# A change to a kernel

A Trainium2 kernel in raw Bass. Each change is traced through the code before it is run; then its result is given, and at the end why.

## The inputs

From the reference program:

~~~python
D_MODEL = 1024
BATCH = 1
SEQ = 256
DEPTH = 1
N_MIXERS = 2
N_ATTN_LAYERS = (DEPTH + N_MIXERS - 1) // N_MIXERS
N_FOURIER_LAYERS = DEPTH // N_MIXERS
N_DIFF_HEADS = 8
DIFF_HEAD_DIM = D_MODEL // N_DIFF_HEADS // 2
DIFF_V_DIM = 2 * DIFF_HEAD_DIM
Q_BLOCK = 128
N_FOURIER_GROUPS = 4
FOURIER_GROUP_DIM = D_MODEL // N_FOURIER_GROUPS
N_EXPERT_GROUPS = 4
EXPERTS_PER_GROUP = 4
N_EXPERTS = N_EXPERT_GROUPS * EXPERTS_PER_GROUP
EXPERT_TOP_K = 2
D_EXPERT = D_MODEL // 2
N_ADA = 6
ADA_INIT_SCALE = 0.5
EPS = 1e-6
N_ATTN_HEADS = 8
ATTN_HEAD_DIM = 64
KV_LATENT = 256
N_IDX_HEADS = 8
IDX_HEAD_DIM = 32
TOPK_MAX = 256
N_RWKV_HEADS = 8
RWKV_HEAD_DIM = 64
DECAY_LORA = 64
AAA_LORA = 64
GATE_LORA = 160
N_GROUPS = 4
EXPERTS_PER_GROUP_2 = 8
N_EXPERTS_2 = N_GROUPS * EXPERTS_PER_GROUP_2
D_EXPERT_2 = 512
TOP_K_EXPERTS = 2
NORM_EPS = 1e-6
GN_EPS = 64e-5
ATTN_W = N_ATTN_HEADS * ATTN_HEAD_DIM
RWKV_W = N_RWKV_HEADS * RWKV_HEAD_DIM
IDX_Q_W = N_IDX_HEADS * IDX_HEAD_DIM
def setup_inputs(seed=0):
    out = dict(first_inputs(seed))
    for name, value in second_inputs(seed + 1).items():
        if name != "x":
            out[name + "_2"] = value
    return out
def setup_inputs(seed=0):
    import zlib
    import numpy as np
    out = dict(_drawn_inputs(seed))
    spreads = {}
    factors = {'norm_mix': 6.666,
     'norm_ffn': 4.158,
     'attn_lam_q1': 3.155,
     'attn_lam_k1': 102.712,
     'attn_lam_q2': 6.639,
     'attn_lam_k2': 8.0,
     'attn_subln': 4.716,
     'router_group_b': 8.0,
     'router_expert_b': 7.964,
     'mix_norm_g_2': 4.313,
     'kv_norm_g_2': 28.621,
     'q_norm_g_2': 30.375,
     'k_norm_g_2': 32.938,
     'rwkv_w2_2': 5.41,
     'rwkv_a0_2': 7.459,
     'rwkv_k_k_2': 200.0,
     'rwkv_k_a_2': 8.0,
     'rwkv_ln_w_2': 200.0,
     'rwkv_ln_b_2': 197.439,
     'moe_norm_g_2': 14.388,
     'router_expert_bias_2': 32.474,
     'rwkv_w0_2': 2.686}
    for name, (base, spread) in spreads.items():
        noise = np.random.default_rng([zlib.crc32(name.encode()), seed]).standard_normal(out[name].shape)
        drawn = base * np.exp(spread * noise) if base else spread * noise
        out[name] = __import__('jax').numpy.asarray(drawn.astype(out[name].dtype))
    for name, factor in factors.items():
        out[name] = (out[name] * factor).astype(out[name].dtype)
    return out
~~~

## The kernel

This version passes the check below. Parts that the changes do not touch are left out, as marked.

~~~python
import math
from contextlib import ExitStack
import numpy as np
import concourse.bass as bass
from concourse import mybir
F32 = mybir.dt.float32
I32 = mybir.dt.int32
ALU = mybir.AluOpType
ACT = mybir.ActivationFunctionType
X = mybir.AxisListType.X
P = 128
S = 256
D = 1024
NT = S // P
KC = D // P
EPS = 1e-6
CELL = 4096
# ... lines 18 to 32 left out
def build(nc, inp, out, debug=None, until=99):
    ctx = ExitStack()
    with ctx:
# ... lines 36 to 38 left out
        def sem(name):
            if name not in sems:
                sems[name] = nc.alloc_semaphore(name)
            return sems[name]
        KEPT = {"v_chain", "p_chain", "ssq", "ms_done", "root", "x_ready", "x_new0", "xn_ready", "hT_psum", "hT_done_v",
                "hT_done_a", "modc_ready",
                "modc_psum", "g_psum", "g_out", "prio", "logits", "masked", "places", "g_shifted", "g_exp", "d12",
# ... lines 46 to 52 left out
        def chain(eng, name):
            count = [0]
            def step(ins):
                count[0] += 1
                ins.then_inc(sem(name), 1)
                eng.wait_ge(sem(name), count[0])
            return step
        v_step = chain(nc.vector, "v_chain")
        p_step = chain(nc.gpsimd, "p_chain")
        ring = sb("ring", 6 * CELL)
        side = sb("side", 2 * CELL)
        acc = sb("acc", 6 * D)
        tmp = sb("tmp", CELL)
        x_sb = sb("x_sb", NT * D)
        xn_sb = sb("xn_sb", NT * D)
        hT_sb = sb("hT_sb", KC * S)
        gate_rows = sb("gate_rows", 2 * D)
        ident = sb("ident", P)
        ones = sb("ones", P)
        before = sb("before", P)
# ... lines 73 to 77 left out
        cond = sb("cond", 2 * KC)
# ... lines 79 to 88 left out
        more = sb("more", 4096)
# ... lines 90 to 113 left out
        def load_perm(sp):
            vectors = (inp["norm_ffn"][0], inp["ada_b"][0, 3 * D:4 * D], inp["ada_b"][0, 4 * D:5 * D],
                       inp["moe_norm_g_2"][0], inp["ada_b_2"][0, 3 * D:4 * D], inp["ada_b_2"][0, 4 * D:5 * D])
            for i, src in enumerate(vectors):
                sp.dma_start(colsP[:, i * KC:(i + 1) * KC], src.rearrange("(p c) -> p c", c=KC)).then_inc(
                    sem("rows_loaded"), 16)
        lam_in = acc[:, 512:768].rearrange("p (v d) -> p v d", v=4)
# ... lines 121 to 124 left out
        def ada_source(w, m, kk):
            return w[2 * kk * P:(2 * kk + 2) * P, m * D:(m + 1) * D].rearrange("(k p) n -> p k n", p=P)
        def first_slot(i):
            if i < 4:
                return side[:, i * 2048:(i + 1) * 2048]
            at = (1 + (i - 4) // 2 * 2) * CELL + i % 2 * 2048
            return ring[:, at:at + 2048]
        def side_slot(i):
            return side[:, ada_turn(i) * 2048:(ada_turn(i) + 1) * 2048].rearrange("p (k n) -> p k n", k=2)
# ... lines 134 to 137 left out
        def load_ada(sp, pieces_):
            for i in pieces_:
                if ada_earlier(i):
                    sp.wait_ge(sem(f"ada_used{ada_turn(i)}"), ada_earlier(i))
                if i < FIRST_ADA:
                    sp.dma_start(first_slot(i), inp["ada_w"][0][i * P:(i + 1) * P, 0:2 * D]).then_inc(sem(f"ada_loaded{i}"), 16)
                else:
                    sp.dma_start(side_slot(i), ada_source(inp["ada_w"][0], i // 4, i % 4)).then_inc(
                        sem(f"ada_loaded{ada_turn(i)}"), 16)
        def ada_ready(eng, i):
            eng.wait_ge(sem(f"ada_loaded{ada_turn(i)}"), 16 * (ada_earlier(i) + 1))
        def ada_op(v, i, h):
            m, k = i // 4, 2 * (i % 4) + h
            a = acc[:, m * D:(m + 1) * D]
            w = side_slot(i)[:, h, :]
            s = cond[:, k:k + 1]
# ... lines 154 to 165 left out
        def ada2_at(k):
            return side[:, k % 2 * CELL:(k % 2 + 1) * CELL]
        def load_ada2(sp, k):
# ... lines 169 to 171 left out
            sp.dma_start(ada2_at(k), inp["ada_w_2"][0][k * P:(k + 1) * P, 2 * D:6 * D]).then_inc(sem(f"ada2_loaded{k % 2}"), 16)
        def ada2_ready(eng, k):
            eng.wait_ge(sem(f"ada2_loaded{k % 2}"), 16 * (k // 2 + 1))
        def sum_ada2_cols(v, k):
            ada2_ready(v, k)
            w, s = ada2_at(k)[:, D:3 * D], cond[:, KC + k:KC + k + 1]
# ... lines 178 to 183 left out
        def sum_ada2_rows(v, k):
            ada2_ready(v, k)
            w, s = ada2_at(k).rearrange("p (m n) -> p m n", m=4)[:, 0:4:3, :], cond[:, KC + k:KC + k + 1]
# ... lines 187 to 192 left out
        def load_gate_bias(sp, dst):
            for i, m in enumerate((2, 5)):
                sp.dma_start(dst[:, i * D:(i + 1) * D], inp["ada_b_2"][0:1, m * D:(m + 1) * D]).then_inc(sem("g2_bias"), 16)
# ... lines 196 to 202 left out
        def mod_columns2(pe, n, bank):
            vec = xn_sb[:, n * D:(n + 1) * D].rearrange("p (q c) -> p c q", c=KC)
# ... lines 205 to 207 left out
        def ada_wait(eng, n):
# ... lines 209 to 211 left out
            for slot, uses in last.items():
                eng.wait_ge(sem(f"ada_used{slot}"), uses)
        def ada_columns(pe, vecs, out_, name, chunks=None, perm=False):
            for n, m in enumerate(vecs):
                for j in range(KC):
                    if chunks is None or n * KC + j in chunks:
                        vec = acc[:, m * D:(m + 1) * D]
# ... lines 219 to 222 left out
        def vec_ready(eng, m):
            i = 4 * m + 3
            eng.wait_ge(sem(f"ada_used{ada_turn(i)}"), ada_earlier(i) + 1)
        def sum_first(pe, k):
            pe.wait_ge(sem(f"ada_loaded{k}"), 16)
            for j in range(4):
                last = pe.matmul(ps[1][32 * j:32 * j + 32, :], cond[:, k:k + 1].broadcast_to((P, 32)),
                                 first_slot(k)[:, j * 512:(j + 1) * 512], start=(k == 0), stop=(k == KC - 1))
            last.then_inc(sem(f"ada_used{k}"), 1)
        def ada_rows(pe, m, bank0, name):
            for n in range(2):
                last = pe.matmul(ps[bank0 + n][:, :], ones[:, :], acc[:, m * D + n * 512:m * D + (n + 1) * 512],
# ... lines 235 to 239 left out
        def rms_scalar(act, n, scr, ready, apart=False):
            def square(t):
                act.wait_ge(sem(ready[0]), ready[1 + t])
                act.activation(scr[:, t * D:(t + 1) * D], x3[:, t, :], ACT.Square,
# ... lines 244 to 255 left out
        def rms_vector(v, n, t, out3, weight=None, name="xn_ready", perm=False):
            v.wait_ge(sem("ssq"), NT * n + t + 1)
            v.tensor_scalar(small[:, 10 + t:11 + t], small[:, 8 + t:9 + t], 1.0 / D, EPS, ALU.mult, ALU.add).then_inc(
# ... lines 259 to 295 left out
        def hT_wait(eng, n, c=KC - 1):
            eng.wait_ge(sem("hT_done_v"), 4 * n + len([x for x in HT_VECTOR if x <= c]))
            a = len([x for x in HT_SCALAR if x <= c])
            if 4 * n + a:
                eng.wait_ge(sem("hT_done_a"), 4 * n + a)
# ... lines 301 to 331 left out
        def load_attn(sp, cells):
            for i in cells:
                sp.dma_start(cell(i), w_cols(inp["attn_w_in"][0], i * 512, (i + 1) * 512)).then_inc(
                    sem(f"m1_loaded{i}"), 16)
        MOE = [[inp["expert_w_gate"][0], inp["expert_w_up"][0], inp["expert_w_down"][0]],
               [inp["expert_w_gate_2"][0], inp["expert_w_up_2"][0], inp["expert_w_down_2"][0]]]
# ... lines 338 to 344 left out
        rows_0 = acc[:, 0:512]
        N_ROWS_B = len(ROWS_B) + 6
        def start_sync(sp):
            for i, name in enumerate(("c", "c_2")):
                sp.dma_start(rowsC[8 * i:8 * i + 8, :], inp[name].rearrange("a (r n) -> (a r) n", n=P)).then_inc(
                    sem("c_loaded"), 16)
            load_ada(sp, range(1))
            sp.dma_start(x3, inp["x"][0].rearrange("(t p) d -> p t d", p=P)).then_inc(sem("x_loaded"), 16)
            load_ada(sp, range(1, 4))
            sp.wait_ge(sem("rows_zero"), 1)
            for name, n in ROWS_A:
                sp.dma_start(rowsA[stA[name]:stA[name] + n, :], inp[name].rearrange("a n -> (a n)").rearrange("(r n) -> r n", n=P)).then_inc(
# ... lines 357 to 359 left out
            for name, n in ROWS_B:
                src = inp[name]
# ... lines 362 to 364 left out
            for i, name in enumerate(("q_norm_g_2", "k_norm_g_2")):
                for h in range(2):
                    sp.dma_start(rowsB[nB + i:nB + i + 1, h * 64:(h + 1) * 64], inp[name]).then_inc(
                        sem("rowsB_loaded"), 16)
            mu = inp["rwkv_mu_2"].rearrange("a n -> (a n)")
# ... lines 370 to 374 left out
            for i, name in enumerate(("attn_lam_q1", "attn_lam_k1", "attn_lam_q2", "attn_lam_k2")):
                sp.dma_start(lam_in[:, i, :], inp[name][0:1, :].broadcast_to((P, 64))).then_inc(
# ... lines 377 to 393 left out
        def start_tensor(pe):
# ... lines 395 to 397 left out
            pe.wait_ge(sem("cond"), 1)
# ... lines 399 to 412 left out
        def start_scalar(act):
            act.wait_ge(sem("c_psum"), 1)
            act.activation(cond[:, :], ps[2][:, 0:16], ACT.Sigmoid).then_inc(sem("sig_c"), 1)
# ... lines 416 to 418 left out
        def start_vector(v):
            v.wait_ge(sem("sig_c"), 1)
            v.tensor_tensor(cond[:, :], cond[:, :], ps[2][:, 0:16], ALU.mult).then_inc(sem("cond"), 1)
# ... lines 422 to 431 left out
        sS = acc[:, 0:1536].rearrange("p (b n) -> p b n", b=3)
        aT = acc[:, 1536:2048].rearrange("p (b n) -> p b n", b=2)
        o_heads = side[:, 6144:8192]
# ... lines 435 to 462 left out
        def gate_add(v, i, bank0):
            v.wait_ge(sem("gb_loaded"), 32)
            v.wait_ge(sem("g_psum"), i + 1)
# ... lines 466 to 469 left out
        if True:
            def attention_sync(sp):
# ... lines 472 to 478 left out
                for i, m in enumerate((2, 5)):
                    sp.dma_start(g_b[:, i, :], inp["ada_b"][0:1, m * D:(m + 1) * D].broadcast_to((P, D))).then_inc(
# ... lines 481 to 483 left out
                sp.dma_start(cell(4), w_cols(inp["attn_w_out"][0], 0, 512)).then_inc(sem("wo1_loaded0"), 16)
                load_expert(sp, 0, (0, 2))
                sp.wait_ge(sem("v_psum"), H)
                sp.dma_start(cell(5), w_cols(inp["attn_w_out"][0], 512, 1024)).then_inc(sem("wo1_loaded1"), 16)
# ... lines 488 to 493 left out
            def attention_tensor(pe):
# ... lines 495 to 578 left out
                ada_rows(pe, 2, 6, "g_psum")
# ... lines 580 to 690 left out
                            ada_op(v, *todo.pop(0))
                    if h == 0:
                        cols_b()
                    if h:
                        first(a)
                        if h < H:
                            fill(1)
                        first(b)
                        if h == 1:
                            lam_final()
                        second(a)
                        second(b)
                        if h == H:
                            gate_add(v, 0, 6)
                            norm_heads(v, 0, slice(0, H - 1))
                        fill(2)
                        third(a)
                        fill(2)
                        third(b)
                    fill(2 * 3)
        NG = 4
        def clear_router(pool, k, ne):
            pool.memset(router_w(ne), 0.0).then_inc(sem("router_clear"), 1)
        def load_router(sp, k, wg, we, bg, be):
            ne = be.shape[1]
            rw = router_w(ne)
            sp.wait_ge(sem("router_clear"), k + 1)
            sp.dma_start(rw[:, :, 0:NG], wg.rearrange("(p c) g -> p c g", p=P)).then_inc(sem(f"router{k}"), 16)
            sp.dma_start(rw[:, :, NG:NG + ne], we.rearrange("(p c) g -> p c g", p=P)).then_inc(sem(f"router{k}"), 16)
            if bg is not None:
                sp.dma_start(tmp[:, 2560:2560 + NG], bg.broadcast_to((P, NG))).then_inc(sem(f"router{k}"), 16)
            sp.dma_start(tmp[:, 2560 + NG:2560 + NG + ne], be.broadcast_to((P, ne))).then_inc(sem(f"router{k}"), 16)
        oT = hT
        def residual(v, g, i, name):
            t, n = g // 2, g % 2
            v.wait_ge(sem(name), g + 1)
            y = tmp[:, g * 512:(g + 1) * 512]
            v_step(v.tensor_tensor(y, ps[g][:, :], g_b[:, i, n * 512:(n + 1) * 512], ALU.mult))
            xs = x3[:, t, n * 512:(n + 1) * 512]
            v.tensor_tensor(xs, xs, y, ALU.add).then_inc(sem(name + "_x"), 1)
        OT_STEPS = ((4, 5), (6,), (0, 1), (2, 3), (7,))
        OT_ORDER = [c for step in OT_STEPS for c in step]
        OT_SCALAR = (2, 3, 4, 5)
# ... lines 734 to 739 stand in the diff
            pool.wait_ge(sem("att_scores"), U)
            clear_router(pool, 0, 16)
            pool.wait_ge(sem("o_sq"), U)
            router_pick(pool, 16)
        def output_tensor(pe):
            pe.wait_ge(sem("g_out"), 1)
            for n, step in enumerate(OT_STEPS):
                if n == 0:
                    pe.wait_ge(sem("o_normed"), 1)
                if step == (0, 1):
                    pe.wait_ge(sem("att_o"), U)
                if step == (7,):
                    pe.wait_ge(sem("o_normed"), 2)
                    pe.wait_ge(sem("oT_done_v"), 1)
                for c in step:
                    for t in range(NT):
                        o = (c % 2) * S + t * P
                        last = pe.transpose(ps[4 + c // 2][:, o:o + P], o3[:, t, c * P:(c + 1) * P], ident[:, :])
                last.then_inc(sem("oT_psum"), 1)
            pe.wait_ge(sem("att_biased"), U)
            for g in range(4):
                t, n = g // 2, g % 2
                if g == 1:
                    pe.wait_ge(sem("modc_ready"), 2)
                if t == 0:
                    pe.wait_ge(sem(f"wo1_loaded{n}"), 16)
                for i, c in enumerate(OT_ORDER):
                    if g == 0:
                        done = [x for x in OT_ORDER[:i + 1] if (x in OT_SCALAR) == (c in OT_SCALAR)]
                        pe.wait_ge(sem("oT_done_a" if c in OT_SCALAR else "oT_done_v"), len(done))
                    last = pe.matmul(ps[g][:, :], oT[:, c, t * P:(t + 1) * P], cell(4 + n)[:, c, :],
                                     start=(i == 0), stop=(i == KC - 1))
                last.then_inc(sem("y1"), 1)
                if g == 2:
                    hT_tensor(pe, 1, 0)
            hT_tensor(pe, 1, 1)
            pe.wait_ge(sem("modc_ready"), 2)
            router_tensor(pe, 0, 16)
            vec_ready(pe, 5)
            pe.wait_ge(sem("y1_x"), 4)
            ada_rows(pe, 5, 2, "g_psum")
        def output_scalar(act):
            for step in OT_STEPS:
# ... lines 783 to 809 left out
        QUAD_TABLES = [acc[:, i * NT * Q_TAB:(i + 1) * NT * Q_TAB].rearrange("p (t n) -> p t n", t=NT) for i in range(3)]
        GROUP_AT = (4, 0, 2)
        def group(g):
            s_ = g % 4
            return ring[:, GROUP_AT[s_] * CELL:(GROUP_AT[s_] + 2) * CELL] if s_ < 3 else side[:, :]
        def opening(quad):
            return isinstance(quad, int) and quad == 0
        def load_group(sp, quad, g):
            j, half = g % 6 // 2, g % 2
            if j < 2 and not opening(quad):
                two = MOE[1][j][bass.ds(4 * quad + 2 * half, 2), :, :].rearrange("e (p c) n -> p e (c n)", p=P)
                sp.dma_start(group(g).rearrange("p (e m) -> p e m", e=2), two).then_inc(sem(f"q_loaded{g % 4}"), 16)
                return
            w = MOE[1][j][bass.ds(4 * quad, 4), :, :].rearrange("e (p c) n -> p e (c n)", p=P)
# ... lines 824 to 830 left out
        def spare(e):
            if e > 2:
                return more[:, (e - 3) * 2048:(e - 2) * 2048]
            return acc[:, 2048 + e * 2048:4096 + e * 2048] if e < 2 else tmp[:, 1792:3840]
# ... lines 835 to 851 left out
        def quad_slots(v, out_, tab, col):
            pos = QUAD_TABLES[0]
            for e in range(4):
                es = slice(e * QSLOTS, (e + 1) * QSLOTS)
                for t in range(NT):
                    p1, m1 = [a[:, t, col + e:col + e + 1] if isinstance(col, int) else a[:, t, bass.ds(col + e, 1)]
# ... lines 858 to 868 left out
        def route(k, ne, has_bg):
# ... lines 870 to 895 left out
            if True:
                def route_pool(pool):
                    pool.iota(prio, pattern=[[-1, 8]], base=8, channel_multiplier=0,
                              allow_small_or_imprecise_dtypes=True).then_inc(sem("prio"), 1)
                    pool.memset(acc[:, 0:2 * D], 0.0).then_inc(sem("ada2_cleared"), 1)
# ... lines 901 to 913 left out
                def route_vector(v):
# ... lines 915 to 977 left out
                    v.tensor_scalar(rounds_i[:, :], rf[:, 0:1], 1.0, None, ALU.add).then_inc(sem(f"rounds{k}"), 1)
                    pair_slots(v, tmp[:, 1280:1536], pos, gate).then_inc(sem(f"oh_done{k}"), 1)
            return route_pool, route_tensor, route_scalar, route_vector
        def experts_quads(afterwards):
# ... lines 982 to 991 left out
            def count_rounds(eng):
                eng.wait_ge(sem("rounds"), 1)
                return eng.value_load(rounds_i[0:1, 0:1], min_val=1, max_val=QROUNDS)
            def quads_sync(sp):
# ... lines 996 to 998 left out
                sp.wait_ge(sem("rounds"), 1)
# ... lines 1000 to 1006 left out
                with sp.Fori(1, NQ // 2) as i:
# ... lines 1008 to 1010 left out
                rounds = count_rounds(sp)
                with sp.If(rounds > 1):
                    with sp.Fori(1, rounds) as q:
                        with sp.Fori(0, NQ // 2) as i:
# ... lines 1015 to 1017 left out
                sp.nop()
                afterwards(sp)
            def quads_tensor(pe):
# ... lines 1021 to 1055 left out
                def down(i, par):
                    g0 = 6 * par + 4
                    first = isinstance(i, int) and par == 0
# ... lines 1059 to 1092 left out
                def own_rows():
                    pe.wait_ge(sem("g2_out"), 4)
                    pe.wait_ge(sem("rounds"), 1)
# ... lines 1096 to 1105 left out
                def quad(i, par):
                    it = 2 * i + par
                    project(i, 6 * par, gate_ps, 2 * it)
                    if isinstance(it, int) and it == 0:
# ... lines 1110 to 1135 left out
                rounds = count_rounds(pe)
                with pe.Fori(1, rounds * (NQ // 2)) as i:
                    quad(i, 0)
                    quad(i, 1)
                for h in range(2):
                    pe.wait_ge(sem(f"q_out{h}_done"), rounds * NQ)
                    scatter(h, True)
            def quads_scalar(act):
# ... lines 1144 to 1152 left out
                rounds = count_rounds(act)
                with act.Fori(0, rounds * NQ) as it:
# ... lines 1155 to 1161 left out
            def quads_vector(v):
                v.wait_ge(sem("g2_out"), 4)
                rounds = count_rounds(v)
                with v.Fori(0, rounds * NQ) as it:
# ... lines 1166 to 1185 left out
        def route_quads():
# ... lines 1187 to 1210 left out
            if True:
# ... lines 1212 to 1235 left out
                def route_vector(v):
# ... lines 1237 to 1247 left out
                        v_step(v.tensor_reduce(best, oh, X, ALU.max))
                        v_step(v.tensor_tensor(oh, oh, per(best, n), ALU.is_equal))
                    first_max(G, NG, gm, em, ohg)
                    v.tensor_tensor(gs, G, per(gm, NG), ALU.subtract).then_inc(sem("g_shifted"), 1)
                    v_step(v.tensor_tensor(prod, E4, ohg.unsqueeze(3).broadcast_to((P, NT, NG, EP)), ALU.mult))
                    v_step(v.tensor_reduce(esel, prod.rearrange("p t g e -> p t e g"), X, ALU.add))
                    first_max(esel, EP, v1, m1, oh1)
                    v_step(v.scalar_tensor_tensor(e2, oh1, -BIG, esel, ALU.mult, ALU.add))
                    first_max(e2, EP, v2, m2, oh2)
                    v.tensor_tensor(d12, v2, v1, ALU.subtract).then_inc(sem("d12"), 1)
                    v.wait_ge(sem("g_exp"), k + 1)
                    v_step(v.tensor_reduce(zs, gs, X, ALU.add))
                    v_step(v.reciprocal(gw, zs))
                    v.wait_ge(sem("d12_exp"), k + 1)
                    v_step(v.tensor_scalar(w1, d12, 1.0, None, ALU.add))
                    v_step(v.reciprocal(w1, w1))
                    v_step(v.tensor_tensor(w1, w1, gw, ALU.mult))
                    v_step(v.tensor_tensor(w2, w1, d12, ALU.mult))
                    v_step(v.tensor_tensor(em_, oh1, oh2, ALU.add))
                    v_step(v.tensor_tensor(oh1, oh1, per(w1, EP), ALU.mult))
                    v_step(v.tensor_tensor(oh2, oh2, per(w2, EP), ALU.mult))
                    v_step(v.tensor_tensor(ew, oh1, oh2, ALU.add))
                    for dst, src in ((mask, em_), (gate, ew)):
                        ins = v.tensor_tensor(dst[:, :, 0:ne].rearrange("p t (g e) -> p t g e", g=NG),
                                              ohg.unsqueeze(3).broadcast_to((P, NT, NG, EP)),
                                              src.unsqueeze(2).broadcast_to((P, NT, NG, EP)), ALU.mult)
                        if dst is mask:
                            ins.then_inc(sem("masked"), 1)
                        else:
                            v_step(ins)
                    v.wait_ge(sem("masked"), k + 1)
                    for t in range(NT):
                        for tab in (mask, gate):
                            v.tensor_copy(tab[:, t, ne:QROUNDS * ne].rearrange("p (q e) -> p q e", q=QROUNDS - 1),
                                          tab[:, t, 0:ne].unsqueeze(1).broadcast_to((P, QROUNDS - 1, ne)))
                    v.wait_ge(sem("places"), k + 1)
                    for t in range(NT):
                        v.tensor_tensor(pos[:, t, 0:QROUNDS * ne].rearrange("p (q e) -> p q e", q=QROUNDS),
                                        ps[1][:, t * ne:(t + 1) * ne].unsqueeze(1).broadcast_to((P, QROUNDS, ne)),
                                        first_slot.unsqueeze(2).broadcast_to((P, QROUNDS, ne)), ALU.subtract)
                    v_step(v.tensor_reduce(cnt, ps[1][:, 2 * ne:3 * ne], X, ALU.max))
                    quad_slots(v, quad_oh, mask, 0).then_inc(sem("q_oh_first"), 1)
                    v_step(v.tensor_tensor(thr, first_slot, cnt.broadcast_to((P, QROUNDS)), ALU.is_lt))
                    v_step(v.tensor_reduce(rf, thr, X, ALU.add))
# ... lines 1292 to 1297 stand in the diff
            pos = pos_t[:, 0:NT * W_TAB].rearrange("p (t n) -> p t n", t=NT)
            mask = mask_t[:, 0:NT * W_TAB].rearrange("p (t n) -> p t n", t=NT)
            gate = gate_t[:, 0:NT * W_TAB].rearrange("p (t n) -> p t n", t=NT)
            xg = hT_sb[:, 0:1024].rearrange("p (c n) -> p c n", c=KC)
            outb = hT_sb[:, 1024:2048]
            hid = tmp[:, 0:FE]
            hidT = tmp[:, FE:2 * FE].rearrange("p (f n) -> p f n", f=FC)
            oh = tmp[:, 1024:1280].rearrange("p (t n) -> p t n", t=NT)
            ohw = tmp[:, 1280:1536].rearrange("p (t n) -> p t n", t=NT)
            pT = tmp[:, 1536:1792]
            y_ps, gate_ps, up_ps, out_ps = ps[0:4], ps[4], ps[5], ps[6:8]
            n = f"{k}"
            SPARE = {0: {0: 1}, 1: {0: 0, 1: 1}}[k]
            def odd(e, j, par):
                return par == 1 and j == 0 and e in SPARE
            def flat(e, j, par):
                if odd(e, j, par):
                    return side[:, SPARE[e] * CELL:(SPARE[e] + 1) * CELL]
                return ring[:, (3 * e + j) * CELL:(3 * e + j + 1) * CELL]
            def dst(e, j, par):
                if odd(e, j, par):
                    return side[:, SPARE[e] * CELL:(SPARE[e] + 1) * CELL].rearrange("p (c n) -> p c n", c=KC)
                return expert_cell(3 * e + j)
            def loaded(e, j, par):
                return sem(f"moe{n}_odd{e}" if odd(e, j, par) else f"moe{n}_loaded{3 * e + j}")
            def wait_loaded(pe, e, j, i, par):
                own = j == 0 and e in SPARE
                pe.wait_ge(loaded(e, j, par), 16 * i + 16 if own else 32 * i + 16 * par + 16)
            def load_weights(sp, e, j, pair, par):
                w = MOE[k][j][bass.ds(2 * pair + e, 1), :, :].rearrange("o (p c) n -> p (o c n)", p=P)
                sp.dma_start(flat(e, j, par), w).then_inc(loaded(e, j, par), 16)
            def load_spared(sp, pair, it, par):
                if not isinstance(it, int):
                    sp.wait_ge(sem("gate_used" + n), it - 1)
                for e in SPARE:
                    load_weights(sp, e, 0, pair, par)
            def load_rest(sp, pair, it, par):
                for j in range(3):
                    for e in range(2):
                        if j or e not in SPARE:
                            sp.wait_ge(sem(("gate_used", "up_used", "down_used")[j] + n), it)
                            load_weights(sp, e, j, pair, par)
            def count_rounds(eng):
# ... lines 1341 to 1357 stand in the diff
                        with sp.Fori(0, NP // 2) as i:
                            for par in range(2):
                                load_spared(sp, 2 * i + par, q * NP + 2 * i + par, par)
                                load_rest(sp, 2 * i + par, q * NP + 2 * i + par, par)
                sp.nop()
                afterwards(sp, rounds * NP)
            def pairs_tensor(pe):
                def gather(half):
                    for c in range(4 * half, 4 * half + 4):
                        for t in range(NT):
                            last = pe.matmul((gate_ps, up_ps)[half][:, (c % 4) * P:(c % 4 + 1) * P],
                                             xn3[:, t, c * P:(c + 1) * P], oh[:, t, :],
                                             start=(t == 0), stop=(t == NT - 1))
                    last.then_inc(sem("gat_psum" + n), 1)
                def project(j, bank, par, gathered=None):
                    for c in range(KC):
                        if gathered is not None and c % 4 == 0:
                            pe.wait_ge(sem("gat_done" + n), gathered + c // 4 + 1)
                        for e in range(2):
                            last = pe.matmul(bank[e * SLOTS:(e + 1) * SLOTS, :], xg[:, c, e * SLOTS:(e + 1) * SLOTS],
                                             dst(e, j, par)[:, c, :], start=(c == 0), stop=(c == KC - 1))
                    return last
                def down():
                    for h in range(2):
                        for f in range(FC):
                            for e in range(2):
                                last = pe.matmul(out_ps[h][e * SLOTS:(e + 1) * SLOTS, :],
                                                 hidT[:, f, e * SLOTS:(e + 1) * SLOTS],
                                                 dst(e, 2, 0)[:, f, h * 512:(h + 1) * 512],
                                                 start=(f == 0), stop=(f == FC - 1))
                        if h == 0:
                            last.then_inc(sem("out0_psum" + n), 1)
                    last.then_inc(sem("down_used" + n), 1)
                def own_rows():
                    pe.wait_ge(sem("rounds" + n), 1)
                    for t in range(NT):
                        for h in range(2):
                            pe.matmul(y_ps[2 * t + h][:, :], ident[:, :], x3[:, t, h * 512:(h + 1) * 512],
                                      start=True, stop=False, skip_group_check=True)
                def scatter(h, stop):
                    for t in range(NT):
                        last = pe.matmul(y_ps[2 * t + h][:, :], pT[:, t * P:(t + 1) * P], outb[:, h * 512:(h + 1) * 512],
                                         start=False, stop=stop, skip_group_check=True)
                        if stop:
                            last.then_inc(sem("y_done" + n), 1)
                def pair(i, par):
# ... lines 1404 to 1407 left out
                    if isinstance(it, int) and it == 0:
# ... lines 1409 to 1438 left out
                rounds = count_rounds(pe)
                with pe.Fori(1, rounds * (NP // 2)) as i:
                    pair(i, 0)
                    pair(i, 1)
                for h in range(2):
                    pe.wait_ge(sem(f"out{h}_done" + n), rounds * NP)
                    scatter(h, True)
            def pairs_scalar(act):
# ... lines 1447 to 1451 left out
                                              bias=modc[:, 3 * KC + c:3 * KC + c + 1])
                    last.then_inc(sem("gat_done" + n), 1)
                take(0, 1)
                take(1, 2)
                rounds = count_rounds(act)
                with act.Fori(0, rounds * NP) as it:
                    act.wait_ge(sem("gate_used" + n), it + 1)
                    act.activation(hid, gate_ps[:, :], ACT.Sigmoid).then_inc(sem("sig_done" + n), 1)
                    take(0, 2 * it + 3)
                    take(1, 2 * it + 4)
                load_sqrt(act, 1)
                for h in range(2):
                    act.wait_ge(sem("y_done" + n), 2 * h + 2)
                    act.activation(x3[:, 1, h * 512:(h + 1) * 512], y_ps[2 + h][:, :], ACT.Copy).then_inc(sem("x_new" + n), 1)
            def pairs_vector(v):
                def slots_of(col):
                    for e in range(2):
                        for t in range(NT):
                            p1, m1, g1 = [a[:, t, bass.ds(col + e, 1)] for a in (pos, mask, gate)]
                            v.tensor_scalar(oh[:, t, e * SLOTS:(e + 1) * SLOTS], slot_ids[:, :], p1, m1,
                                            ALU.is_equal, ALU.mult)
                            last = v.tensor_scalar(ohw[:, t, e * SLOTS:(e + 1) * SLOTS], slot_ids[:, :], p1, g1,
                                                   ALU.is_equal, ALU.mult)
                    last.then_inc(sem("oh_done" + n), 1)
                def body(it, side):
                    v.wait_ge(sem("sig_done" + n), it + 1)
                    v.tensor_tensor(hid, gate_ps[:, :], hid, ALU.mult).then_inc(sem("silu" + n), 1)
                    v.wait_ge(sem("pT_psum" + n), it + 1)
                    v.tensor_copy(pT, out_ps[1][:, 0:256]).then_inc(sem("pT_done" + n), 1)
                    slots_of(2 * it + 2)
                    v.wait_ge(sem("silu" + n), it + 1)
                    v.wait_ge(sem("up_used" + n), it + 1)
                    v.tensor_tensor(hid, up_ps[:, :], hid, ALU.mult).then_inc(sem("hid_done" + n), 1)
                    v.wait_ge(sem("hidT_psum" + n), it + 1)
                    v.tensor_copy(hidT, out_ps[0][:, :].rearrange("p (f n) -> p f n", f=FC)).then_inc(
                        sem("hidT_done" + n), 1)
                    if side is not None:
                        side(v, it)
                    v.wait_ge(sem("out0_psum" + n), it + 1)
                    v.tensor_tensor(outb[:, 0:512], out_ps[0][:, :], g_b[:, 1, 0:512], ALU.mult).then_inc(
                        sem("out0_done" + n), 1)
                    v.wait_ge(sem("down_used" + n), it + 1)
                    v.tensor_tensor(outb[:, 512:1024], out_ps[1][:, :], g_b[:, 1, 512:1024], ALU.mult).then_inc(
# ... lines 1495 to 1506 stand in the diff
            return pairs_sync, pairs_tensor, pairs_scalar, pairs_vector
        def ada2_side(eng, it):
            ws, a = acc[:, 2 * D:4 * D], acc[:, 0:2 * D]
# ... lines 1510 to 1519 stand in the diff
                sem("nf_loaded"), 16)
            load_ada2(sp, 0)
            sp.wait_ge(sem("gate_used0"), last_pair)
            load_ada2(sp, 1)
        route_pool, route_tensor, route_scalar, route_vector = route(0, 16, True)
        pairs_sync, pairs_tensor, pairs_scalar, pairs_vector = experts(0, 16, ada2_side, after_first)
        with nc.Block() as block:
            @block.sync
            def _(sp):
                start_sync(sp)
                attention_sync(sp)
                output_sync(sp)
                pairs_sync(sp)
            @block.gpsimd
            def _(pool):
                start_pool(pool)
                attention_pool(pool)
                output_pool(pool)
                route_pool(pool)
            @block.tensor
            def _(pe):
                start_tensor(pe)
                attention_tensor(pe)
                output_tensor(pe)
                route_tensor(pe)
                pairs_tensor(pe)
            @block.scalar
            def _(act):
                start_scalar(act)
                attention_scalar(act)
                output_scalar(act)
                route_scalar(act)
                pairs_scalar(act)
            @block.vector
            def _(v):
                start_vector(v)
                attention_vector(v)
                output_vector(v)
                route_vector(v)
                pairs_vector(v)
        if debug and until <= 5:
            debug(nc, sem, locals())
            return
# ... lines 1563 to 1574 left out
        def at(event, n=1):
            for names in COUNTED.values():
                if event in names:
                    return [i + 1 for i, x in enumerate(names) if x == event][n - 1]
            raise KeyError(event)
        w_in = inp["w_in_2"][0]
        sq6 = acc[:, 0:1024]
        st6 = acc[:, 3584:3840]
# ... lines 1583 to 1673 left out
        if True:
            def project_sync(sp):
# ... lines 1676 to 1680 left out
                sp.dma_start(kv_up, inp["w_kv_up_2"][0].rearrange("(c p) n -> p c n", p=P)).then_inc(sem("kv_up_loaded"), 16)
# ... lines 1682 to 1694 left out
                p2_load(sp, LORA, lora[0:64, 0:512], inp["rwkv_w2_2"][0])
                p2_load(sp, LORA, lora[64:128, 0:512], inp["rwkv_a2_2"][0])
                p2_load(sp, LORA, lora[:, 512:1024], inp["rwkv_g2_2"][0][0:128, :])
                p2_load(sp, LORA, lora[0:32, 1024:1536], inp["rwkv_g2_2"][0][128:160, :])
# ... lines 1699 to 1764 left out
            def project_scalar(act):
# ... lines 1766 to 1774 left out
                act.activation(acc[:, 4096:5120], tmp[:, 0:1024], ACT.Square).then_inc(sem("pj_out"), 1)
# ... lines 1776 to 1796 left out
            def project_vector(v):
# ... lines 1798 to 1815 left out
                head_norm(v, acc[:, 4096:5120], 16, "pj_out", "q", tmp[:, 0:1024])
# ... lines 1817 to 1822 left out
        k_tok = side[:, 0:1024].rearrange("p (t d) -> p t d", t=NT)
        vv_tok = side[:, 1024:2048].rearrange("p (t d) -> p t d", t=NT)
        qT2 = side[:, 2048:3072].rearrange("p (c s) -> p c s", c=4)
        kT2 = side[:, 3072:4096].rearrange("p (c s) -> p c s", c=4)
        latT = side[:, 4096:4608].rearrange("p (c s) -> p c s", c=2)
        work = acc[:, 5120:5632].rearrange("p (t s) -> p t s", t=NT)
        drop = side[:, 5120:5632].rearrange("p (t s) -> p t s", t=NT)
        dst2 = side[:, 5632:6144].rearrange("p (t s) -> p t s", t=NT)
        o_tok = side[:, 6144:7168].rearrange("p (t d) -> p t d", t=NT)
        oaT = side[:, 7168:8192].rearrange("p (c s) -> p c s", c=4)
        RL = 8
        rl = acc[:, 1024:1024 + RL * S].rearrange("p (b s) -> p b s", b=RL)
        lg = acc[:, 0:768].rearrange("p (b s) -> p b s", b=3)
        ee = acc[:, 2560:3072].rearrange("p (b s) -> p b s", b=2)
        eT = acc[:, 3072:3584].rearrange("p (b s) -> p b s", b=2)
# ... lines 1838 to 1844 left out
        if True:
# ... lines 1846 to 1951 left out
            def sparse_scalar(act):
# ... lines 1953 to 1955 left out
                for i in range(4):
# ... lines 1957 to 1959 left out
                    if i == 1:
                        act.wait_ge(sem("kv_out"), 2)
                        act.activation(sq6, side[:, 0:1024], ACT.Square).then_inc(sem("k_act"), 1)
# ... lines 1963 to 1982 left out
            def sparse_vector(v):
# ... lines 1984 to 2002 left out
                for r in range(TOPK // 8):
# ... lines 2004 to 2009 left out
                    for x in BESIDE.get(r, ()):
                        if x == "k":
                            head_norm(v, sq6, 48, "k_act", "k", side[:, 0:1024])
                        elif isinstance(x, int):
# ... lines 2014 to 2059 left out
        eP, ePrev, eN, bonus, t1, t2_ = [acc[:, i * 1024:(i + 1) * 1024] for i in range(6)]
        tl = tmp[:, :].rearrange("p (w c s) -> p w c s", w=4, c=4)
        rT_, aT_, kT_, bT_ = [tmp[:, i * 1024:(i + 1) * 1024] for i in range(4)]
        toks = side[:, 0:4096].rearrange("p (w t d) -> p w t d", w=4, t=NT)
        v_tk, k_tk, b_tk = [toks[:, i, :, :] for i in range(3)]
        UX = more[:, 0:2048].rearrange("p (t h d) -> p t h d", t=NT, h=8)
        tw = side[:, 4096:4352]
        sgl = side[:, 4352:4864].rearrange("p (c s) -> p c s", c=2)
# ... lines 2068 to 2212 left out
        Yv = acc[:, 1024:2048].rearrange("p (t h d) -> p t h d", t=NT, h=8)
        y_tok = acc[:, 2048:3072].rearrange("p (t h d) -> p t h d", t=NT, h=8)
        MT = side[:, 4096:6144].rearrange("p (q c d) -> p q c d", q=4, c=NC)
        NN = ring[:, c5:c5 + 2048].rearrange("p (q c d) -> p q c d", q=4, c=NC)
        SS = side[:, 2048:4096].rearrange("p (q c d) -> p q c d", q=4, c=NC)
        INV = acc[:, 4096:6144].rearrange("p (u n) -> p u n", u=16)
        OFF = [acc[:, 2048 + u * P:2048 + (u + 1) * P] if u < 8 else
# ... lines 2220 to 2227 left out
        exp_v = [side[:, 6144 + i * 512:6144 + (i + 1) * 512] if i < 2 else
                 side[:, 3072 + (i - 2) * 512:3072 + (i - 1) * 512] for i in range(4)]
        ZZ = [more[:, 2048 + i * S:2048 + (i + 1) * S] for i in range(3)]
        WW = [more[:, 2816 + i * S:2816 + (i + 1) * S] for i in range(2)]
        INNER, ACROSS, SOLVED, TURNED, MAP_M, MAP_N, GATE_A = range(7)
        branch_w = [cell(i, 4, 1024) for i in range(2)]
        if True:
# ... lines 2235 to 2250 left out
            def recur_sync(sp):
# ... lines 2252 to 2254 left out
                sp.dma_start(blocks_a[0:P * 2048].rearrange("(p n) -> p n", p=P), acc[:, 4096:6144]).then_inc(sem("n16_put"), 16)
# ... lines 2256 to 2265 left out
                for i, name in enumerate(("w_branch_attn_2", "w_branch_rwkv_2")):
                    sp.wait_ge(sem("side_gate"), 2 + 4 * (i + 1))
                    sp.dma_start(branch_w[i], inp[name][0].rearrange("(c p) n -> p c n", p=P)).then_inc(
                        sem(f"branch_loaded{i}"), 16)
            def recur_pool(pool):
                pool.wait_ge(sem("prep_act"), at("tok_out", 3))
                cm = chunk_of.unsqueeze(2).broadcast_to((P, 4, 64))
                for u in range(16):
# ... lines 2274 to 2276 left out
                    for i, src in enumerate((b_tk, v_tk)):
# ... lines 2278 to 2280 left out
            def recur_tensor(pe):
# ... lines 2282 to 2294 left out
                def products(p):
                    if p >= 2:
                        pe.wait_ge(sem("i_masked"), 2 * p - 2)
                    for i, left in enumerate((bT_, kT_)):
# ... lines 2299 to 2483 left out
        sa_sb = [acc[:, 4096 + t * 512:4096 + (t + 1) * 512].rearrange("p (h d) -> p h d", h=8) for t in range(NT)]
        sq7 = acc[:, 5120:6144]
        st7 = small[:, 24:40]
        y_flat = acc[:, 2048:3072].rearrange("p (t d) -> p t d", t=NT)
        orT = ch4(side[:, 0:1024])
        gate_bias = side[0:1, 0:2048]
        out_w = [cell(2), side[:, CELL:2 * CELL].rearrange("p (c n) -> p c n", c=KC)]
        if True:
            def scan_sync(sp):
                sp.wait_ge(sem("side_gate"), 14)
                sp.dma_start(out_w[0], w_cols(inp["w_out_2"][0], 0, 512)).then_inc(sem("out_loaded0"), 16)
# ... lines 2495 to 2678 left out
        mrg = acc[:, 2048:4096].rearrange("p (c s) -> p c s", c=8)
        mrg_half = acc[:, 0:2048].rearrange("p (c s) -> p c s", c=8)
        if True:
            def merge_sync(sp):
                sp.wait_ge(sem("attn_branch"), 8)
                sp.dma_start(out_w[1], w_cols(inp["w_out_2"][0], 512, 1024)).then_inc(sem("out_loaded1"), 16)
                load_router(sp, 1, inp["router_group_w_2"][0], inp["router_expert_w_2"][0], None, inp["router_expert_bias_2"])
# ... lines 2686 to 2809 left out
OUT_SHAPE = (1, S, D)
def kernel(**inputs):
# ... lines 2812 to 2814 left out
    arrays, inp = {}, {}
    for name, value in inputs.items():
# ... lines 2817 to 2820 left out
        inp[name] = nc.dram_tensor("in_" + name, a.shape, mybir.dt.from_np(a.dtype), kind="ExternalInput").ap()
    out = nc.dram_tensor("out_x", OUT_SHAPE, F32, kind="ExternalOutput").ap()
    build(nc, inp, out)
    r = run_bass_kernel_spmd(nc, [arrays], core_ids=[0])
    return r.results[0]["out_x"]
~~~

## The check

Each version is built for the chip and then run in the instruction-level simulator with its race detector on. The run must end, and the outputs must be finite and agree with the reference within bounds. A version can fail by a data race, a semaphore race, a deadlock, NaN or inf, wrong values, a read of memory that it has not written, or a refusal by the build. The simulator fills memory that was never written with NaN and refuses most reads of bytes that still belong to an earlier tile.

## Change 1, to the kernel above

~~~diff
--- before.py
+++ after.py
@@ -734,6 +734,8 @@
         def output_sync(sp):
             load_router(sp, 0, inp["router_group_w"][0], inp["router_expert_w"][0].rearrange("d g e -> d (g e)"),
                         inp["router_group_b"], inp["router_expert_b"].rearrange("a g e -> a (g e)"))
+            load_row_chunk(sp, 0)
+            load_row_chunk(sp, 1)
             sp.wait_ge(sem("y1"), 4)
             load_expert(sp, 0, (4, 5))
         def output_pool(pool):
@@ -1292,6 +1294,15 @@
                     v.tensor_scalar(rounds_i[:, :], rf, 1.0, None, ALU.max).then_inc(sem("rounds"), 1)
                     quad_slots(v, tmp[:, 1280:1536].rearrange("p (t n) -> p t n", t=NT), gate, 0).then_inc(sem("q_oh_done"), 1)
             return route_pool, route_tensor, route_scalar, route_vector
+        ROW_CHUNKS = [more[:, 0:2 * D], more[:, 2 * D:4 * D], acc[:, 4 * D:6 * D]]
+        SIDE_PAIRS = KC - 1 - len(ROW_CHUNKS)
+        def load_row_chunk(sp, k):
+            sp.dma_start(ROW_CHUNKS[k], inp["ada_w_2"][0][k * P:(k + 1) * P, 0:2 * D]).then_inc(sem("row_chunk"), 16)
+        def sum_row_chunks(v):
+            a = acc[:, 0:2 * D]
+            v.wait_ge(sem("row_chunk"), 16 * len(ROW_CHUNKS))
+            for k, w in enumerate(ROW_CHUNKS):
+                v_step(v.scalar_tensor_tensor(a, w, cond[:, KC + k:KC + k + 1], a, ALU.mult, ALU.add))
         def experts(k, ne, sides, afterwards):
             NP = ne // 2
             W_TAB = ROUNDS * ne + 2
@@ -1341,17 +1352,23 @@
                 eng.wait_ge(sem("rounds" + n), 1)
                 return eng.value_load(rounds_i[0:1, 0:1], min_val=1, max_val=ROUNDS)
             def pairs_sync(sp):
+                sp.wait_ge(sem("g_psum"), 2)
+                load_row_chunk(sp, 2)
+                sides(sp, 0)
                 sp.wait_ge(sem("rounds" + n), 1)
-                sides(sp, 0)
                 load_spared(sp, 1, 1, 1)
-                with sp.Fori(1, NP // 2) as i:
+                def next_pairs(i, side):
                     for par in (1, 0):
                         it = 2 * i - par
                         load_spared(sp, it + 1, it + 1, 1 - par)
                         load_rest(sp, it, it, par)
-                        sides(sp, it)
+                        if side:
+                            sides(sp, it)
+                with sp.Fori(1, SIDE_PAIRS // 2 + 1) as i:
+                    next_pairs(i, True)
+                with sp.Fori(SIDE_PAIRS // 2 + 1, NP // 2) as i:
+                    next_pairs(i, False)
                 load_rest(sp, NP - 1, NP - 1, 1)
-                sides(sp, NP - 1)
                 rounds = count_rounds(sp)
                 with sp.If(rounds > 1):
                     with sp.Fori(1, rounds) as q:
@@ -1495,12 +1512,11 @@
                         sem("out1_done" + n), 1)
                 rounds = count_rounds(v)
                 v.wait_ge(sem("ada2_cleared"), 1)
-                with v.Fori(0, NP) as it:
+                sum_row_chunks(v)
+                with v.Fori(0, SIDE_PAIRS + 1) as it:
                     body(it, sides)
-                with v.If(rounds > 1):
-                    with v.Fori(NP, rounds * NP) as it:
-                        body(it, None)
-                v.nop()
+                with v.Fori(SIDE_PAIRS + 1, rounds * NP) as it:
+                    body(it, None)
                 for h in range(2):
                     v.wait_ge(sem("y_done" + n), 2 * h + 1)
                     v.tensor_copy(x3[:, 0, h * 512:(h + 1) * 512], y_ps[h][:, :]).then_inc(sem("x_new" + n), 1)
@@ -1510,10 +1526,10 @@
             if eng is nc.sync:
                 if not isinstance(it, int) or it:
                     eng.wait_ge(sem("ada2_row_used"), it)
-                eng.dma_start(ws, inp["ada_w_2"][0][bass.ds(it * P, P), 0:2 * D]).then_inc(sem("ada2_row_loaded"), 16)
+                eng.dma_start(ws, inp["ada_w_2"][0][bass.ds((it + len(ROW_CHUNKS)) * P, P), 0:2 * D]).then_inc(sem("ada2_row_loaded"), 16)
             else:
                 eng.wait_ge(sem("ada2_row_loaded"), 16 * it + 16)
-                eng.scalar_tensor_tensor(a, ws, cond[:, bass.ds(it + KC, 1)], a, ALU.mult, ALU.add).then_inc(
+                eng.scalar_tensor_tensor(a, ws, cond[:, bass.ds(it + KC + len(ROW_CHUNKS), 1)], a, ALU.mult, ALU.add).then_inc(
                     sem("ada2_row_used"), 1)
         def after_first(sp, last_pair):
             sp.dma_start(g_b[:, 0, :], inp["norm_final"].rearrange("(a n) -> a n", a=1).broadcast_to((P, D))).then_inc(
~~~

### Trace

1. The hunks in order.
   - `output_sync`: DMAs into `more[:, 0:2048]` and `more[:, 2048:4096]`, before the `y1` wait.
   - Before `experts`: defines `ROW_CHUNKS` (the third is `acc[:, 4096:6144]`), `SIDE_PAIRS`, `load_row_chunk`, `sum_row_chunks`; new semaphore `row_chunk`.
   - `pairs_sync`: waits `g_psum` 2, loads chunk 2, moves `sides(sp, 0)` ahead of the `rounds` wait, splits the loop, drops `sides(sp, NP - 1)`.
   - `pairs_vector`: sums the chunks, then runs `Fori(0, SIDE_PAIRS + 1)` with sides and `Fori(SIDE_PAIRS + 1, rounds * NP)` without.
   - `ada2_side`: row and `cond` index shifted by 3.

2. Coverage of the contraction. `KC` = 8, so `SIDE_PAIRS` = 8 - 1 - 3 = 4. Chunks take k = 0, 1, 2 with `cond[:, KC + k]`, columns 8, 9, 10. The streamed part takes `it` 0..4: rows from `(it + 3) * P`, that is k = 3..7, and columns `it + 11` = 11..15. Eight terms, each once. The last row slice is 896:1024 and the last column is 15 of 16, both in bounds.

3. Sync loop by hand. `NP` = 16 // 2 = 8. First `Fori(1, 3)`: i = 1 gives `it` 1, 2; i = 2 gives `it` 3, 4; each calls `sides`. Second `Fori(3, 4)`: i = 3 gives `it` 5, 6 without sides. Then `load_rest(sp, 7, 7, 1)`. The old `Fori(1, 4)` also gave 1..6, so the weight loads and their `loaded` counts are unchanged. Side loads are 0..4, five in all, ending `ada2_row_loaded` at 80.

4. Vector loop. Bodies 0..4 wait `ada2_row_loaded` 16, 32, 48, 64, 80; all are reached. The second loop covers 5..7 for one round and 5..15 for two. Since `min_val=1`, its end is at least 8, so dropping the `If` is harmless: the loop always has work. The `it + 1` waits inside `body` continue without a gap.

5. Could `ws` be overwritten while read? Load `it` waits `ada2_row_used >= it`, raised by the vector instruction of body `it - 1`. At it = 4 it waits for 4, supplied by body 3. One load is in flight on this semaphore at a time, so the partial sums of the 16 increments cannot mix.

6. Read-after-write on `a = acc[:, 0:2048]`. Consecutive vector instructions do not make this safe without a wait. In `sum_row_chunks` each operation goes through `v_step`, which increments `v_chain` and waits for the new count. Body 0 follows the third such wait. Body 1 waits for load 1, issued only after `ada2_row_used` 1, so the chain holds through body 4. The zeroing by the pool is covered by `v.wait_ge(sem("ada2_cleared"), 1)`, still ahead of the sums.

7. `row_chunk` shared by three DMAs: is a mixed count possible? The Trainium skill's DMA page warns that two transfers in flight on one semaphore can satisfy an intermediate wait early. The only wait is for 48, the complete total, so nothing partial is accepted. Each chunk is written once.

8. Chunk 2 overwrites `acc[:, 4096:6144]`, modulation vectors 4 and 5. Vector 5 is read by `ada_rows(pe, 5, 2, "g_psum")`. Does 2 mean that call finished? The calls are m = 2, then m = 5, and `gate_add` waits `i + 1`, which fits one increment per call; the increment line itself is left out. The column transforms of vectors 3 and 4 are represented by `modc_ready` 2, waited on the tensor queue before this call. Matmuls complete in program order, so earlier tensor reads are finished too.

9. Moved `sides(sp, 0)` writes `acc[:, 2048:4096]`, vectors 2 and 3. Vector 2 was read by the first `ada_rows`, vector 3 through the columns before `modc_ready` 2. The removed cover is the `rounds` wait: would routing use this range as scratch? Printed pieces of routing name `tmp[:, 1280:1536]`, `rf`, and the zeroed `acc[:, 0:2048]`; the placement of `pos_t`, `mask_t`, `gate_t` and the masks is left out. No printed access conflicts. `load_spared(sp, 1, 1, 1)` still stands behind the `rounds` wait, so the write to `side` is as before.

10. Chunks 0 and 1 into `more`. Printed users are `spare(e)` for the second expert stage, `UX`, `ZZ`, `WW`, all after the first block. Could attention be using `more`? `load_router` first waits `router_clear` 1, which the pool raises after `att_scores` U, so every score product is behind these writes. Probabilities, values and outputs could still be live then; their placement is left out except `o_heads = side[:, 6144:8192]`, `sS` and `aT` in `acc`. Nothing printed places them in `more`. This is the riskiest unseen point.

11. Who rewrites chunk bytes before the sum? `more` has no printed writer in this block, and `acc[:, 4096:6144]` none after the ada sums: the expert stage uses `hT_sb`, `tmp`, `ring` and `side`. `tmp` is not a chunk.

12. Deadlock. The sync queue needs `g_psum` 2, which needs `y1_x` 4, raised on the vector queue, and the router loads and `wo1_loaded`, both issued earlier on sync. The tensor queue reaches that call without needing any later sync load. The vector queue then needs 48 on `row_chunk`, and chunk 2 follows `g_psum` directly. Tensor work in the pair loop may stall for the sums, but no sync instruction up to chunk 2 waits on the pair loop. Closed.

13. Totals changed: `ada2_row_used` now ends at 5, not 8. A reader of the old total would hang. The printed waits on it are only those in `ada2_side`; lines inside `load_ada2` are left out, and its printed increments use other names. The parameter `side` of `next_pairs` does not reach `flat`, which closes over the outer buffer.

14. Operand legality. Chunk operands are [128, 2048] fp32 in SBUF at partition 0, with a [128, 1] scalar. Both tensor inputs start in one quadrant. No SBUF is added; one semaphore is, against the 256 on the core, of which some are reserved.

15. Weighing. Counts, indices and the accumulate chain all close. The riskiest new access is the early write over the `acc` vectors, closed by `sp.wait_ge(sem("g_psum"), 2)`; the leftover doubt is a hidden attention buffer in `more` or routing scratch in `acc`, which would be a data race. The forecast is a pass.

Verdict before the run: it passes the check (chance of passing: 75 in 100).

### Result

The version failed with a data race.

~~~text
RaceCondition: Single-core race (core 0)
READ(ring) without proper synchronization with prior op WRITE(ring) that updates moe0_loaded0 to 64, but this READ only waited on moe0_loaded0 >= 48. The prior op is SDMA packets on HWDGE queue of SP (qSPDynamicHW) engines 0,1,2,3,4,5,6,7,8,9,10,11,12,13,14,15 (#111 on engine 0).
Prior Instruction I-254 :  SP DMACopy out=[dt.float32@ring_set:[[24576, 128], [1, 4096]]] in=[dt.float32@in_expert_w_gate_set+6291456:[[4096, 128], [1, 4096]]] queue=qSPDynamicHW mode=Copy oob_is_err=True cce_op=AluOpType.bypass single_packet=False ant_dge_precooked=True  update:S[moe0_loaded0]+=16
Current Instruction I-1338 :  PE Matmult wait:S[gat_done0]>=R[PE_tmp_1335] out=[dt.float32@ps4_set:[[512, 64], [1, 512]]] in=[dt.float32@ring_set:[[24576, 128], [1, 512]], dt.float32@hT_sb_set:[[2048, 128], [1, 64]]] start_tensor_calc=True stop_tensor_calc=False tile_size=(128, 64) tile_position=(0, 0) 
~~~

## Trying a fix

The write I-254 starts at offset 6291456 = 12 * 524288: expert 12, hence pair 6 at `it` 6, which lifts `moe0_loaded0` to 64. The racing matmul waited for 48, so it reads pair 4 from the same ring cell. The added `with sp.Fori(SIDE_PAIRS // 2 + 1, NP // 2) as i:` is `Fori(3, 4)`, one trip. The offset is printed as a constant, so likely that loop hands out a plain integer. `load_spared` then skips its `gate_used0` wait at `if not isinstance(it, int):`, and the same skip hits pair 7 in `side`. A repair must supply waits for 5 and 6 there. Mending the test in `load_spared` covers both and keeps the split loop; only the opening call with `it` 1 needs no wait.

~~~diff
--- before.py
+++ after.py
@@ -1339,5 +1339,5 @@
                 sp.dma_start(flat(e, j, par), w).then_inc(loaded(e, j, par), 16)
             def load_spared(sp, pair, it, par):
-                if not isinstance(it, int):
+                if not isinstance(it, int) or it > 1:
                     sp.wait_ge(sem("gate_used" + n), it - 1)
                 for e in SPARE:
~~~

Pair 6 now waits for `gate_used0` 5, after pair 4 read the ring cell, and pair 7 waits for 6, after pair 5 read the spare cell. These are the waits of the unsplit loop, so they add no cycle, and the opening load still skips a zero wait. What remains is a second fault hidden so far: an unprinted reader of `ada2_row_used` expecting 8, or a late user of `more` or `acc`. A pass is favoured. Chance of passing: 83 in 100.

The patched version passed the check.

The pass bears out the reading marked "likely": the edited test emits something new only for a plain integer `it`, so the one-trip loop does hand one out. The patched version was not run on a chip. The tensor instruction that raises `gate_used0` stands in left-out lines of `pair`; that its count of 5 marks the end of pair 4's gate reads is inferred from `gate_used0` being awaited for `it + 1` in `pairs_scalar`, and agrees with the pass. The patch cures the fault by restoring the waits of the unsplit loop, and gives up no part of the change. `ada2_side` needs no such mend, since its test already waits for any nonzero `it`.

## Why change 1 failed

The rule comes from the code: `load_spared` emits its reuse wait by the Python type of `it`, while the need for that wait depends on its value. Within the pair loop's own loads and reads, only the first load of a spared cell has no earlier read to wait for. Before the change, `Fori(1, NP // 2)` had three trips and a register index, so every load inside it was guarded. The other waits do not stand in: before pair 6's load, `load_rest` for pair 4 waits for 4 at most, which leaves pair 4's own reads open. A chip could be harmed too, since nothing holds the DMA back from weights still being read (not run).

The trace in hindsight. Step 3 went wrong. It ran `Fori(3, 4)` by hand and concluded "the weight loads and their `loaded` counts are unchanged". The counts are unchanged, but the waits inside `load_spared` were not traced. The step took for granted that they came out as in the old three-trip loop.

The printed line `if not isinstance(it, int):` makes the guard depend on the type of `it`, and step 3's own bounds gave a loop of one trip. `ada2_side` handles both types with `if not isinstance(it, int) or it:`, a contrast that would have raised the question.

Step 15's "Counts, indices and the accumulate chain all close" therefore passed over the reuse of the weight cells, and placed the leftover doubt in `more` and `acc`, which the message does not name.

To carry over. When a loop is split or its bounds shrink to one trip, check every helper in its body that branches on `isinstance(it, int)`, and confirm that, when the index is a constant, the reuse wait is still emitted wherever an earlier read of the buffer needs it.
